# A change to a kernel

A Trainium2 kernel in raw Bass. Each change is traced through the code before it is run; then its result is given, and at the end why.

## The inputs

From the reference program:

~~~python
D_MODEL = 2048
BATCH = 1
SEQ = 256
DEPTH = 1
HEAD_DIM = 128
N_ATTN_HEADS = 8
ATTN_WIDTH = N_ATTN_HEADS * HEAD_DIM
N_CONV_GROUPS = 8
CONV_CH = N_CONV_GROUPS * HEAD_DIM
MIX_WIDTH = ATTN_WIDTH + CONV_CH
IN_COLS = 3 * ATTN_WIDTH + 2 * CONV_CH
CONV_K = 31
MOBA_BLOCK = 256
MOBA_TOPK = 3
Q_CHUNK = 128
D_FF = -(-8 * D_MODEL // (3 * 256)) * 256
N_MOD = 6
RMS_EPS = 1e-6
LN_EPS = 1e-5
NEG_INF = -1e30
CTX_LEN = 256
GRID_W = 64
N_MIXERS = 3
MIXER_NA = 0
MIXER_GMLP = 1
MIXER_CONV = 2
NA_HEADS = 16
HEAD_DIM_2 = D_MODEL // NA_HEADS
WIN_H = 8
WIN_W = 16
QROWS = 2
GM_WIDTH = 2 * D_MODEL
GM_GROUPS = 16
GM_GROUP_DIM = GM_WIDTH // GM_GROUPS
GM_CHUNK = 128
FFN_DIM = 5504
EPS = 1e-6
_drawn_inputs = setup_inputs
def setup_inputs(seed=0):
    out = dict(first_inputs(seed))
    for name, value in second_inputs(seed + 1).items():
        if name != "x":
            out[name + "_2"] = value
    return out
def setup_inputs(seed=0):
    import zlib
    import numpy as np
    out = dict(_drawn_inputs(seed))
    spreads = {}
    factors = {'mix_pre_g': 8.0,
     'mix_post_g': 8.0,
     'conv_b': 5.942,
     'conv_ln_g': 8.0,
     'conv_ln_b': 8.0,
     'ffn_pre_g': 7.252,
     'ffn_post_g': 8.0,
     'norm_mix_g_2': 8.0,
     'b_ada_2': 3.362,
     'na_q_g_2': 8.0,
     'na_k_g_2': 8.0,
     'na_rpb_2': 8.0,
     'ffn_conv_b_2': 42.974,
     'norm_ffn_g_2': 8.0}
    for name, (base, spread) in spreads.items():
        noise = np.random.default_rng([zlib.crc32(name.encode()), seed]).standard_normal(out[name].shape)
        drawn = base * np.exp(spread * noise) if base else spread * noise
        out[name] = __import__('jax').numpy.asarray(drawn.astype(out[name].dtype))
    for name, factor in factors.items():
        out[name] = (out[name] * factor).astype(out[name].dtype)
    return out
~~~

## The kernel

This version passes the check below. Parts that the changes do not touch are left out, as marked.

~~~python
from contextlib import ExitStack
import concourse.bass as bass
from concourse import mybir
F32 = mybir.dt.float32
F32R = mybir.dt.float32r
ALU = mybir.AluOpType
ACT = mybir.ActivationFunctionType
AX = mybir.AxisListType.X
P = 128
D = 2048
KD = D // P
SEQ = 256
NT = SEQ // P
HD = 128
C = 512
GH = C // HD
TILE = 1024
RING = 4
CT = KD * C // TILE
H1 = 8
TAPS = 31
FF1 = 5632
# ... lines 23 to 38 left out
T_FF1 = T_OUT1 + 2 * KD
T_DOWN1 = T_FF1 + 2 * NCH * CT
T_QKV2 = T_DOWN1 + 2 * (FF1 // P)
T_OUT2 = T_QKV2 + 12 * CT
T_FF2 = T_OUT2 + 2 * KD
T_DOWN2 = T_FF2 + 2 * NCH * CT
T_END = T_DOWN2 + 2 * (FF2 // P)
UNITS = 2 * KD
def program(nc, ins, out):
    ctx = ExitStack()
    with ctx:
# ... lines 50 to 61 left out
        h_hi, h_lo = h_both[:, 0, :, :], h_both[:, 1, :, :]
# ... lines 63 to 67 left out
        acc0 = at("acc0", [P, D], 112 * KB)
        acc1 = at("acc1", [P, D], 120 * KB)
        ff = at("ff", [P, 48, SEQ], 128 * KB)
        hc_hi = at("hc_hi", [P, KD, SEQ], 144 * KB, F32R)
        hc_lo = at("hc_lo", [P, KD, SEQ], 160 * KB, F32R)
# ... lines 73 to 89 left out
        diag = at("diag", [P, 4, P], E + 24 * KB)
        ctx_n = [at("ctx_n0", [P, D], E + 8 * KB), at("ctx_n1", [P, D], E - 4 * KB)]
# ... lines 92 to 107 left out
        junk_h = at("junk_h", [P, TILE], E + 4 * KB)
        out_bufs = (at("gy_o", [P, NT, TILE], 144 * KB), at("scr_o", [P, NT, TILE], 168 * KB))
        down_bufs = (at("gy_d", [P, NT, TILE], 32 * KB), at("scr_d", [P, NT, TILE], 48 * KB))
        h_f = at("h_f", [P, 2, C], E + 20 * KB)
# ... lines 112 to 122 left out
        ident = at("ident", [P, P], S0)
        ones = at("ones", [P, P], S0 + 512)
# ... lines 125 to 129 left out
        cols = at("cols", [P, 10, KD], S0 + 4064)
        stat = at("stat", [P, 64], S0 + 4704)
# ... lines 132 to 136 left out
        ps = ctx.enter_context(nc.psum_tensor("ps", [P, 8, C], F32))
        table_d = nc.dram_tensor("rpb_table", (H2 * DR, GRID, LANES), F32, kind="Internal").ap()
        skew_d = nc.dram_tensor("rpb_skewed", (GRID, H2 * DR, GRID), F32, kind="Internal").ap()
        TABLE_PARTS = 8
        TABLE_ROWS = H2 * DR // TABLE_PARTS
        TABLE_DMAS = H2 + 2 * TABLE_PARTS + 1
        def sem(name):
            return ctx.enter_context(nc.semaphore(name))
# ... lines 145 to 147 left out
        tile_used = sem("tile_used")
# ... lines 149 to 158 left out
        ada_used = sem("ada_used")
# ... lines 160 to 171 left out
        tr_done = [sem(f"tr_done{i}") for i in range(2)]
        tr_free = [sem(f"tr_free{i}") for i in range(2)]
# ... lines 174 to 176 left out
        xn_ready = sem("xn_ready")
        hhi_ready = sem("hhi_ready")
        hlo_ready = sem("hlo_ready")
        sig_ready = sem("sig_ready")
        conv_step = sem("conv_step")
# ... lines 182 to 187 stand in the diff
        sq_ready = sem("sq_ready")
        sq_read = sem("sq_read")
        later_done = sem("later_done")
        half_read = sem("half_read")
        half_squares = sem("half_squares")
        x_half = sem("x_half")
# ... lines 194 to 209 left out
        x_ready = sem("x_ready")
        dve_step = sem("dve_step")
        act_step = sem("act_step")
# ... lines 213 to 219 stand in the diff
            m += n
        USE0 = {"a0": 0, "k1": 1, "gate1": 3, "qkv2": 3 + NCH, "gate2": 11 + NCH}
        USE1 = {"g": 0, "v1": 2, "up1": 4, "kc2": 4 + NCH, "up2": 8 + NCH}
        USE2 = {"a1": 0, "q1": 1, "ff1": 3, "qkv2": 3 + NCH}
        F_OUT1, F_DOWN1 = 0, KD
        F_OUT2 = F_DOWN1 + 2 * (FF1 // P)
        F_DOWN2 = F_OUT2 + KD
        ORDER1 = [*range(GH), *range(H1, KD), *range(GH, H1)]
        ORDER2 = list(range(KD))
# ... lines 229 to 234 stand in the diff
        PER_GROUP = 2 * GH
        CONV_ROUNDS = [(tap, 0, 4) for tap in range(TAPS)] + [(tap, 4, 6) for tap in range(TAPS)]
# ... lines 237 to 440 left out
            def link(ins_):
                steps[0] += 1
                ins_.then_inc(pool_step, 1)
                pool.wait_ge(pool_step, steps[0])
# ... lines 445 to 543 left out
        def _(act):
            steps = [0]
            def link(ins_):
                steps[0] += 1
                ins_.then_inc(act_step, 1)
                act.wait_ge(act_step, steps[0])
            def hi(T, j):
                s = j % RING
                act.wait_ge(raw_landed[s], T * (16 // RING) + 16 * (j // RING + 1))
                act.wait_ge(tile_used, T + j + 1)
                act.activation(w_hi[:, s, :], raw[:, s, :], ACT.Copy).then_inc(hi_ready, 1)
# ... lines 555 to 563 left out
            act.wait_ge(tr_done[0], 1)
            act.activation(cact[:, :], ps[:, 6, 0:48], ACT.Silu).then_inc(cact_ready, 1)
            act.activation(vecs[:, :], ps[:, 6, 0:112], ACT.Copy).then_inc(tr_free[0], 2)
            link(act.activation(stat[:, 63:64], ones[:, 0:1], ACT.Copy))
            def row_squares(ss, src, n, hold=None):
                if hold is not None:
                    act.wait_ge(*hold)
                act.activation(junk[:, :], src, ACT.Square, accum_out=stat[:, 32 + n % 4:33 + n % 4]).then_inc(ss_ready, 1)
# ... lines 572 to 595 stand in the diff
                row_squares(t, x[:, NT - 1 - t, :], t)
            act.wait_ge(tr_done[1], 1)
            act.activation(cvec[:, :], ps[:, 7, 0:24 + H1 * TAPS], ACT.Copy).then_inc(tr_free[1], 1)
            act.wait_ge(tr_done[1], 2)
            act.activation(fcw[:, :, :], ps[:, 7, 0:344].rearrange("p (t r) -> p t r", t=4), ACT.Copy).then_inc(tr_free[1], 1)
# ... lines 601 to 703 left out
            def half_stats(norm, phase, ts=(1, 0)):
                if norm is None:
                    return
                for t in ts:
                    if norm:
                        y = ps[:, 4 * t:4 * t + 2, :].rearrange("p b n -> p (b n)")
                        link(act.activation(junk_h[:, :], y, ACT.Square, accum_out=stat[:, 44 + t:45 + t]))
                        act.activation(stat[:, 46 + t:47 + t], stat[:, 44 + t:45 + t], ACT.Identity,
                                       scale=1.0 / D, bias=eps_rms[:, :]).then_inc(half_squares, 1)
                    else:
                        x_first(phase, t)
            def y_stat(n, t):
                y = ps[:, 4 * t + 2:4 * t + 4, :].rearrange("p b n -> p (b n)")
                link(act.activation(junk_h[:, :], y, ACT.Square, accum_out=stat[:, 48 + t:49 + t]))
                act.activation(stat[:, 36 + n % 4:37 + n % 4], stat[:, 48 + t:49 + t], ACT.Sqrt,
                               scale=1.0 / D, bias=stat[:, 46 + t:47 + t]).then_inc(std_ready, 1)
            def x_first(phase, t):
                act.wait_ge(x_half, 2 * phase + 2 - t)
                link(act.activation(junk_h[:, :], x[:, t, 0:TILE], ACT.Square, accum_out=stat[:, 50 + t:51 + t]))
                link(act.activation(stat[:, 52 + t:53 + t], stat[:, 50 + t:51 + t], ACT.Identity,
                                    scale=1.0 / D, bias=eps_rms[:, :]))
            def x_stat(n, phase, t):
                act.wait_ge(x_ready, 2 * phase + 2 - t)
# ... lines 727 to 748 stand in the diff
                    stage_hi(o_first(m)[0], order[m])
            def out_rest(T0, order, norm, phase):
                act.activation(stat[:, 61:62], ones[:, 0:1], ACT.Sqrt)
# ... lines 752 to 759 left out
            for i in range(2):
# ... lines 761 to 801 left out
                for g in range(H1):
                    act.wait_ge(ln_ready, g // 2 + 1)
                    act.activation(ff[:, 8 + g, :], ff[:, 8 + g, :], ACT.Silu,
                                   scale=cvec[:, H1 + g:H1 + g + 1], bias=cvec[:, 2 * H1 + g:2 * H1 + g + 1])\
                        .then_inc(silu_done, 1)
                act.wait_ge(silu_done, H1)
                attention(PER_GROUP, M["att1"], NT, lambda h: slice(GH + h, GH + h + 1),
# ... lines 809 to 816 stand in the diff
                def one(m, k):
                    hi(T0, m)
# ... lines 819 to 863 left out
            for t in range(NT):
                act.dma_start(ctx_n[t][:, :], ins["ctx_2"][0, t * P:(t + 1) * P, :]).then_inc(ctx_landed, 16)
            def ctx_stats(o):
                if o == 4:
# ... lines 868 to 879 stand in the diff
                SQ = i * 3 + 1
                def squares(b, n):
                    act.wait_ge(sq_read, SQ + n)
                    act.activation(p_t[:, :, :], ps[:, 2 * b:2 * b + 2, :], ACT.Square).then_inc(sq_ready, 1)
                    act.wait_ge(head_ss, i * 3 + (n + 1))
                    act.activation(stat[:, 16:24], stat[:, 8:16], ACT.Sqrt, scale=1.0 / HD,
                                   bias=eps_rms[:, :]).then_inc(head_std, 1)
# ... lines 887 to 927 left out
            attention(3 * PER_GROUP + UNITS1, M["att2"], 2 * NT, lambda h: slice(3 * GH + h, 3 * GH + h + 1),
# ... lines 929 to 935 stand in the diff
                act.activation(z_of[pair][:, 0:groups, :], ps[:, 4 * pair:4 * pair + groups, SEQ:2 * SEQ], ACT.Copy)\
                    .then_inc(zlo_ready, 1)
            def middle_tap(pair, col, groups):
                for g in range(groups):
                    act.activation(conv_t[:, g, :], z_of[pair][:, g, :], ACT.Identity,
                                   scale=fcw[:, 1, bass.ds(col + g, 1)],
                                   bias=fcw[:, 3, bass.ds(col + g, 1)]).then_inc(cv_ready, 1)
# ... lines 943 to 981 left out
        def _(dve):
            steps = [0]
            def link(ins_, off=0):
                steps[0] += 1
                ins_.then_inc(dve_step, 1)
                dve.wait_ge(dve_step, off + steps[0])
            def lo(T, j):
                s = j % RING
                dve.wait_ge(hi_ready, T + (j + 1))
                dve.tensor_tensor(w_lo[:, s, :], raw[:, s, :], w_hi[:, s, :].bitcast(F32), ALU.subtract).then_inc(lo_ready, 1)
            def unit(n, k, half, vec, acc, then_ctx=None):
# ... lines 993 to 995 left out
                ins_ = dve.scalar_tensor_tensor(out=a, in0=ada[:, half, :], scalar=cact[:, bass.ds(k + vec * KD, 1)],
                                                in1=a, op0=ALU.mult, op1=ALU.add)
                if then_ctx is not None:
                    a2 = then_ctx[:, half * TILE:(half + 1) * TILE]
                    ins_ = dve.scalar_tensor_tensor(out=a2, in0=ada[:, half, :], scalar=cact[:, bass.ds(k + 2 * KD, 1)],
# ... lines 1001 to 1008 left out
            def clear(acc):
                dve.memset(acc[:, :], 0.0).then_inc(acc_clear, 1)
# ... lines 1011 to 1020 left out
            def gate_rows(M_, post=None):
                for c in range(4):
                    b = c % 2
                    dve.wait_ge(tr_done[b], M_ + c // 2 + 1)
                    dst = acc0[:, c * C:(c + 1) * C]
                    if post is not None:
                        ins_ = dve.tensor_tensor(dst, ps[:, 6 + b, :], post[:, c * C:(c + 1) * C], ALU.mult)
                    else:
                        ins_ = dve.tensor_copy(dst, ps[:, 6 + b, :])
                    ins_.then_inc(tr_free[b], 1)
            def rows_rstd(n):
                dve.wait_ge(std_ready, n + 1)
                r = stat[:, 40 + n % 4:41 + n % 4]
                link(dve.reciprocal(r, stat[:, 36 + n % 4:37 + n % 4]))
                return r
# ... lines 1036 to 1059 stand in the diff
            for n in range(8):
                e, t = n // 2, 1 - n % 2
# ... lines 1062 to 1065 left out
            def shift_of(q):
                b, m_ = sums_bank(q)
                idx, k = (1, 3)[q >= 8], sums_of(q)[1] * 4
# ... lines 1069 to 1230 left out
                def beside(u):
                    mixer_lo(T + 3 * CT + u + 3)
                    conv_sums(conv_rounds(u))
                    conv_taps()
# ... lines 1235 to 1237 left out
            def half_gated(norm, phase, bufs, ts=(1, 0)):
                gy = bufs[0]
                for t in ts:
                    if norm:
                        dve.wait_ge(half_squares, 2 * phase + 2 - t)
                    y = ps[:, 4 * t:4 * t + 2, :].rearrange("p b n -> p (b n)")
                    dve.tensor_tensor(gy[:, t, :], y, acc0[:, 0:TILE], ALU.mult).then_inc(half_read, 1)
                if not norm:
                    for t in ts:
# ... lines 1247 to 1281 stand in the diff
                    out_tile(T0, F0, order, m)
                    if m == KD + RING + 1:
                        half_gated(norm, phase, out_bufs)
                    units(m)
# ... lines 1286 to 1296 left out
            for g in range(0, H1, 2):
                dve.tensor_tensor(cv[:, g:g + 2, :], cv[:, g:g + 2, :], rstd_ln[:, :].unsqueeze(1).to_broadcast([P, 2, SEQ]),
                                  ALU.mult).then_inc(ln_ready, 1)
            def beside_out1(u):
                out_tile(T_OUT1, F_OUT1, ORDER1, BESIDE + 1 + u)
                if u in SC2_ATT:
                    scale_unit(SC2_LN + 2 + SC2_ATT.index(u))
            def later_sc2(m):
                if m in SC2_OUT:
                    scale_unit(SC2_LN + 2 + len(SC2_ATT) + m - SC2_OUT[0])
# ... lines 1307 to 1314 stand in the diff
                    for n in range(CT):
                        lo(T, n + 3)
                        units(i, n)
# ... lines 1318 to 1405 left out
            def d_g1_middle(m):
                if m in G1_MIDDLE:
                    u = G1_MIDDLE.index(m)
                    unit(UNITS * 8 + 8 + u, (8 + u) // 2, u % 2, 1, acc1)
            def d_bias(i, j):
                if j == 3:
# ... lines 1412 to 1431 stand in the diff
            QKV2_LINKS = 3 + 3 * PER_GROUP
            def qkv2(i, looped, shift=0, sec=0, following=True):
                T = T_QKV2 + i * (3 * CT)
                Mb = i * 7 + (M["qkv2"] + shift)
# ... lines 1436 to 1482 left out
            out_tile(T_OUT2, F_OUT2, ORDER2, BESIDE)
            softmax(3 * PER_GROUP + UNITS1, M["att2"], 2 * NT, bias_t, 3 * (32 * GH),
# ... lines 1485 to 1492 stand in the diff
            def z_sum(pair, i, groups=GH):
                dve.wait_ge(zlo_ready, 2 * i + (pair + 1))
                z = z_of[pair][:, 0:groups, :]
                dve.tensor_tensor(z, ps[:, 4 * pair:4 * pair + groups, 0:SEQ], z, ALU.add).then_inc(pair_free[pair], 1)
# ... lines 1497 to 1563 left out
                dve.wait_ge(ff_ready, 2 * NCH + 1)
            K = FF2 // P
# ... lines 1566 to 1572 stand in the diff
            pe.sem_inc(tile_used, RING)
            pe.sem_inc(ada_used, 2 + 4 * UNITS)
            pe.sem_inc(ut_done, 1)
            for s in pair_free:
                pe.sem_inc(s, 1)
# ... lines 1578 to 1594 stand in the diff
                            pe.matmul(o, hi_[:, k, a], wl, start=False, stop=False)
                            mm = pe.matmul(o, lo_[:, k, a], wh, start=False, stop=(k == KD - 1))
# ... lines 1597 to 1611 stand in the diff
                if j == 0:
                    pe.wait_ge(pair_free[pair], use + 1)
                for kk in range(2):
                    k = 2 * j + kk
                    for g in range(width // P):
# ... lines 1617 to 1620 left out
                        mm = pe.matmul(o, w_lo[:, s, a], h_hi[:, k, :], start=False,
                                       stop=(k == KD - 1 and (g % 2 == 1 or g == width // P - 1)))
                mm.then_inc(tile_used, 1)
            def wide_tile(T, j0, j, part, use, width=C):
                s = (j0 + j) % RING
                pe.wait_ge(lo_ready, T + (j0 + j + 1 + RING))
                if j == 0:
                    pe.wait_ge(pair_free[part], use + 1)
                for kk in range(2):
                    k = 2 * j + kk
                    for g in range(width // P):
                        a = slice(kk * width + g * P, kk * width + (g + 1) * P)
                        pe.matmul(ps[:, 4 * part + g, :].rearrange("p (a n) -> p a n", a=2), w_hi[:, s, a],
                                  h_both[:, :, k, :], start=(k == 0), stop=False)
                        mm = pe.matmul(ps[:, 4 * part + g, 0:SEQ], w_lo[:, s, a], h_hi[:, k, :], start=False,
                                       stop=(k == KD - 1))
                mm.then_inc(tile_used, 1)
# ... lines 1638 to 1650 left out
            def sum_columns(acc, m_, bank=6):
                for b in range(2):
                    bank_free(b, m_)
                    for k in range(8):
                        kk = 8 * b + k
                        mm = pe.matmul(ps[:, bank + b, k:k + 1], acc[:, kk * P:(kk + 1) * P], ones[:, 0:1],
                                       start=True, stop=True)
                    mm.then_inc(tr_done[b], 1)
            def sum_rows(m_, acc=acc0):
                for c in range(4):
                    b = c % 2
# ... lines 1662 to 1688 stand in the diff
            pe.wait_ge(vec_landed, 16 * 7)
            pe.transpose(ps[:, 6, 0:112], st_vec[:, :], ident[0:112, 0:112]).then_inc(tr_done[0], 2)
            def group(g):
                q, kg_ = g // 4, g % 4
                slot = slot_of(g)
                b, m_ = sums_bank(q)
                if kg_ == 0:
                    pe.wait_ge(tr_free[b], m_)
# ... lines 1697 to 1885 left out
            for g in range(H1):
                mm = pe.matmul(ps[:, 7, 0:SEQ], mean1[:, :], sq_ln[:, g * SEQ:(g + 1) * SEQ], start=(g == 0), stop=(g == H1 - 1))
            mm.then_inc(tr_done[1], 1)
            out_first(T_OUT1, F_OUT1, None, range(1, 2))
            attention(PER_GROUP, M["att1"], NT, qkv_written, lambda u: out_tile(T_OUT1, F_OUT1, BESIDE + u), tight=True)
            def second_scale():
                pe.wait_ge(half_read, 2)
                pe.wait_ge(half_squares, 2)
# ... lines 1894 to 1900 stand in the diff
                    for t in range(NT):
                        mm = pe.transpose(ps[:, bank + g // 2, (g % 2 * NT + t) * P:(g % 2 * NT + t + 1) * P],
                                          u_tok[:, t, g * P:(g + 1) * P], ident[:, :])
                mm.then_inc(ut_done, 1)
            def gate_up_1(start_, end):
                with pe.Fori(start_, end) as i:
                    T = T_FF1 + CT + i * (2 * CT)
                    def middle():
# ... lines 1909 to 1953 left out
            def first_scale():
                pe.wait_ge(ada_used, 2 + 8 * UNITS)
                pe.wait_ge(pair_free[2], USE2["ff1"] + NCH + 1)
# ... lines 1957 to 1959 left out
            K = FF1 // P
            down_phase(T_DOWN1, F_DOWN1, K, M["lat"], ((0, USE0["gate1"] + NCH), (2, USE2["ff1"] + NCH - 1)),
                       (1, USE1["up1"] + NCH),
# ... lines 1963 to 1975 stand in the diff
                def q_columns():
                    pe.wait_ge(pair_free[2], i * 2 + (USE2["qkv2"] + 2))
                    to_columns(nat_a, Mb)
                def k_columns():
                    pe.wait_ge(pair_free[0], i * 2 + (USE0["qkv2"] + 2))
# ... lines 1981 to 1983 left out
                def v_written():
# ... lines 1985 to 1991 stand in the diff
                              lambda u: chunk_tile(T, 3 * CT, u, [(*lat, 2, i * 2 + (USE2["qkv2"] + 2))]))
            with pe.Fori(0, 2) as i:
                qkv2(i)
            pe.wait_ge(ada_used, 2 + 10 * UNITS)
            sum_columns(acc1, M["b_sh2"])
            qkv2(2, 1)
            qkv2(3, 1, False)
            out_first(T_OUT2, F_OUT2, ((0, USE0["qkv2"] + 8), (2, USE2["qkv2"] + 8)), range(2))
            attention(3 * PER_GROUP + UNITS1, M["att2"], 2 * NT, none, lambda u: out_tile(T_OUT2, F_OUT2, BESIDE + u), tight=True)
# ... lines 2001 to 2007 stand in the diff
                sum_rows(M["b_g2"])
            for start_, end in ((0, 4), (4, 5), (5, NCH - 2)):
                with pe.Fori(start_, end) as i:
                    T = T_FF2 + CT + i * (2 * CT)
                    if start_ == 5:
                        for b in range(2):
                            pe.wait_ge(tr_free[b], M["end"])
# ... lines 2015 to 2028 left out
def kernel(**inputs):
# ... lines 2030 to 2034 left out
    for name in _INS:
        a = np.ascontiguousarray(inputs[name])
        arrays[f"in_{name}"] = a
        ins[name] = nc.dram_tensor(f"in_{name}", a.shape, mybir.dt.from_np(a.dtype), kind="ExternalInput").ap()
# ... lines 2039 to 2042 left out
~~~

## The check

Each version is built for the chip and then run in the instruction-level simulator with its race detector on. The run must end, and the outputs must be finite and agree with the reference within bounds. A version can fail by a data race, a semaphore race, a deadlock, NaN or inf, wrong values, a read of memory that it has not written, or a refusal by the build. The simulator fills memory that was never written with NaN and refuses most reads of bytes that still belong to an earlier tile. The race detector takes semaphore waits and drains, with what follows from them, as order. Queue order serves between TensorE's matmuls and transposes, except in the row-tile case below; on another engine it does not order a compute instruction's write after an earlier compute instruction's read, whatever the distance. It also counts as data races, when nothing orders them, two engines on one PSUM bank and 32-partition quadrant, reads included; two matmuls from different row tiles of one tiling mode into one bank and quadrant; and two Pool instructions in which different Q7 cores both read or both write the same 16 partitions, the cores being counted from each operand's start partition. A wait on an engine's compute instruction covers its earlier compute instructions. Most reads of SBUF or PSUM bytes last written under another tensor's name are refused, padding included.

## Change 1, to the kernel above

~~~diff
--- before.py
+++ after.py
@@ -182,6 +182,10 @@
         conv_prod = sem("conv_prod")
         conv_add = sem("conv_add")
         std_ready = sem("std_ready")
+        g1_sums = sem("g1_sums")
+        g1_read = sem("g1_read")
+        ctx_std = sem("ctx_std")
+        ctx_scaled = sem("ctx_scaled")
         head_ss = sem("head_ss")
         head_std = sem("head_std")
         dev_ready = sem("dev_ready")
@@ -213,7 +217,7 @@
         M, m = {}, 0
         for name, n in (("vec", 2), ("start", 8), ("a_g1", 4), ("a_sh2", 2), ("att1a", 4), ("a_sh2b", 2),
                         ("ln", 1), ("att1", 4), ("a_sc2", 1), ("x2", 4), ("a_g2", 2),
-                        ("b_sh1", 2), ("b_sc1", 2), ("lat", 4), ("ctx", 4), ("b_g1", 2),
+                        ("b_sh1", 2), ("b_sc1", 2), ("lat", 4), ("ctx", 4),
                         ("qkv2", 14), ("b_sh2", 1), ("qkv2b", 10), ("att2", 4), ("b_sc2", 1), ("x7", 4),
                         ("b_g2", 2), ("end", 0)):
             M[name] = m
@@ -229,6 +233,8 @@
         BESIDE = 3
         G1_MIDDLE = (44, 45, 46, 47, 50, 52, 54, 56, 57, 58)
         PH_OUT1, PH_DOWN1, PH_OUT2, PH_DOWN2 = range(4)
+        ROWS_TURN = ((1, 0), (1, 1), (0, 0), (0, 1), (1, 2), (0, 2), (1, 3), (0, 3))
+        ROWS_PLAIN = tuple((1 - o, e) for e in range(4) for o in range(NT))
         def down_parts(K):
             return K // 4, -(-K // 4) + 4
         UNITS1 = 16
@@ -572,24 +578,32 @@
                 act.wait_ge(ss_ready, ss + 1)
                 act.activation(stat[:, 36 + n % 4:37 + n % 4], stat[:, 32 + n % 4:33 + n % 4], ACT.Sqrt,
                                scale=1.0 / D, bias=eps_rms[:, :]).then_inc(std_ready, 1)
-            def modulated(n0, m_, e, idx):
-                for o in range(NT):
-                    t = NT - 1 - o
-                    n = n0 + 2 * e + o
-                    act.wait_ge(tr_done[t], m_ + e + 1)
-                    if n >= 2:
-                        act.wait_ge(hlo_ready, n - 1)
-                    for k in range(4):
-                        kk = 4 * e + k
-                        s = act.activation(h_f[:, o, k * P:(k + 1) * P], ps[:, 6 + t, k * P:(k + 1) * P], ACT.Identity,
-                                           scale=cols[:, idx, kk:kk + 1], bias=cols[:, idx + 1, kk:kk + 1])
-                    s.then_inc(tr_free[t], 1)
-            def first_chunk(T, n0, m_, idx, extra=lambda n: None):
-                modulated(n0, m_, 0, idx)
+            def modulated(n0, m_, s_, order, idx):
+                e, b, n = order[s_][1], 1 - s_ % 2, n0 + s_
+                act.wait_ge(tr_done[b], m_ + s_ // 2 + 1)
+                if n >= 2:
+                    act.wait_ge(hlo_ready, n - 1)
+                for k in range(4):
+                    kk = 4 * e + k
+                    s = act.activation(h_f[:, s_ % 2, k * P:(k + 1) * P], ps[:, 6 + b, k * P:(k + 1) * P], ACT.Identity,
+                                       scale=cols[:, idx, kk:kk + 1], bias=cols[:, idx + 1, kk:kk + 1])
+                s.then_inc(tr_free[b], 1)
+            def ctx_modulated(e):
+                for b in range(2):
+                    act.wait_ge(tr_done[b], M["ctx"] + e + 1)
+                    act.wait_ge(hlo_ready, 24 + 2 * e + b - 1)
+                    for k in range(2):
+                        kk = 4 * e + 2 * b + k
+                        s = act.activation(h_f[:, b, k * SEQ:(k + 1) * SEQ], ps[:, 6 + b, k * SEQ:(k + 1) * SEQ], ACT.Identity,
+                                           scale=cols[:, 6, kk:kk + 1], bias=cols[:, 7, kk:kk + 1])
+                    s.then_inc(tr_free[b], 1)
+            def first_chunk(T, n0, m_, idx):
+                for s_ in (0, 1):
+                    modulated(n0, m_, s_, ROWS_PLAIN, idx)
                 for n in range(CT):
                     if n < 3:
-                        modulated(n0, m_, n + 1, idx)
-                    extra(n)
+                        for s_ in (2 * n + 2, 2 * n + 3):
+                            modulated(n0, m_, s_, ROWS_PLAIN, idx)
                     hi(T, n + 3)
             act.wait_ge(x_landed, 16)
             for t in range(NT):
@@ -727,22 +741,37 @@
                 link(act.activation(junk_h[:, :], x[:, t, TILE:D], ACT.Square, accum_out=stat[:, 54 + t:55 + t]))
                 act.activation(stat[:, 36 + n % 4:37 + n % 4], stat[:, 54 + t:55 + t], ACT.Sqrt,
                                scale=1.0 / D, bias=stat[:, 52 + t:53 + t]).then_inc(std_ready, 1)
-            def boundary(n, phase, Tend, norm):
-                if norm:
-                    act.wait_ge(later_done, phase + 1)
-                    act.wait_ge(half_squares, 2 * phase + 2)
-                    y_stat(n, 1)
-                    x_first(phase, 1)
-                    act.wait_ge(tile_used, Tend + RING)
-                    y_stat(n + 1, 0)
-                    n += 2
+            def boundary(n, phase, Tend):
                 x_stat(n, phase, 1)
                 hi(Tend, 0)
-                if norm:
-                    x_first(phase, 0)
                 hi(Tend, 1)
                 x_stat(n + 1, phase, 0)
                 hi(Tend, 2)
+            def turn(n, phase, Tend, n0, m_, idx, beside=lambda n: None):
+                def rows(s_):
+                    modulated(n0, m_, s_, ROWS_TURN, idx)
+                act.wait_ge(later_done, phase + 1)
+                act.wait_ge(half_squares, 2 * phase + 2)
+                y_stat(n, 1)
+                hi(Tend, 0)
+                x_first(phase, 1)
+                x_stat(n + 1, phase, 1)
+                act.wait_ge(tile_used, Tend + RING)
+                y_stat(n + 2, 0)
+                hi(Tend, 1)
+                rows(0)
+                x_first(phase, 0)
+                rows(1)
+                hi(Tend, 2)
+                x_stat(n + 3, phase, 0)
+                hi(Tend, 3)
+                rows(2)
+                for j in range(5):
+                    rows(3 + j)
+                    hi(Tend, 4 + j)
+                for j in range(9, CT + 3):
+                    beside(j - 9)
+                    hi(Tend, j)
             def out_tile(T0, order, m):
                 hi(T0, m)
                 if m < KD:
@@ -809,8 +838,7 @@
                           lambda u: out_tile(T_OUT1, ORDER1, BESIDE + 1 + u), tight=True)
             act.wait_ge(o_used, UNITS1)
             out_rest(T_OUT1, ORDER1, True, PH_OUT1)
-            boundary(2, PH_OUT1, T_FF1, True)
-            first_chunk(T_FF1, 8, M["x2"], 2)
+            turn(2, PH_OUT1, T_FF1, 8, M["x2"], 2)
             FIRST_ROWS = (2, 3, 4)
             def down_phase(T0, F0, K, norm, phase, after_first, late=lambda o: None):
                 a, b = down_parts(K)
@@ -868,12 +896,17 @@
                     row_squares(2, ctx_n[1][:, :], 6, (ctx_landed, 16 * NT))
                 if o == 6:
                     row_squares(3, ctx_n[0][:, :], 7)
+                if o in (9, 11):
+                    t = int(o == 9)
+                    act.wait_ge(ctx_std, 2 - t)
+                    act.activation(ctx_n[t][:, :], ctx_n[t][:, :], ACT.Copy, scale=stat[:, 43 - t:44 - t]).then_inc(ctx_scaled, 1)
             def last_u():
                 columns_of_u(NCH - 1, 6)
                 act.wait_ge(pair_free[2], USE2["ff1"] + NCH + 1)
             down_phase(T_DOWN1, F_DOWN1, FF1 // P, True, PH_DOWN1, last_u, ctx_stats)
-            boundary(8, PH_DOWN1, T_QKV2, True)
-            first_chunk(T_QKV2, 16, M["lat"], 4, lambda n: modulated(24, M["ctx"], n - 4, 6) if n >= 4 else None)
+            turn(8, PH_DOWN1, T_QKV2, 16, M["lat"], 4, ctx_modulated)
+            for e in range(2, 4):
+                ctx_modulated(e)
             def qkv2(i, shift=0, following=True):
                 T = T_QKV2 + i * (3 * CT)
                 Mb = i * 7 + (M["qkv2"] + shift)
@@ -929,7 +962,7 @@
                       lambda u: out_tile(T_OUT2, ORDER2, BESIDE + 1 + u), tight=True)
             act.wait_ge(o_used, UNITS1 + 32)
             out_rest(T_OUT2, ORDER2, False, PH_OUT2)
-            boundary(12, PH_OUT2, T_FF2, False)
+            boundary(12, PH_OUT2, T_FF2)
             first_chunk(T_FF2, 32, M["x7"], 8)
             def z_low(pair, T, groups):
                 chunk_wait(T, (pair + 1) * CT)
@@ -1036,24 +1069,28 @@
             def make_diag(n, slot):
                 r = rows_rstd(n)
                 dve.tensor_scalar(diag[:, slot, :], ident[:, :], r, None, ALU.mult).then_inc(xn_ready, 1)
-            def split(n0, m_, e, hi_, lo_):
-                for o in range(NT):
-                    t = NT - 1 - o
-                    n = n0 + 2 * e + o
-                    f = h_f[:, o, :].rearrange("p (k n) -> p k n", k=4)
-                    at_ = (slice(None), slice(4 * e, 4 * e + 4), slice(t * P, (t + 1) * P))
-                    dve.wait_ge(tr_free[t], m_ + e + 1)
-                    dve.tensor_copy(hi_[at_], f).then_inc(hhi_ready, 1)
-                    dve.wait_ge(hhi_ready, n + 1)
-                    dve.tensor_tensor(lo_[at_], f, hi_[at_].bitcast(F32), ALU.subtract).then_inc(hlo_ready, 1)
-            def first_chunk(T, n0, m_, units, extra=lambda n: None):
-                split(n0, m_, 0, h_hi, h_lo)
+            def split(n, b, m_, at_, f, hi_, lo_):
+                dve.wait_ge(tr_free[b], m_)
+                dve.tensor_copy(hi_[at_], f).then_inc(hhi_ready, 1)
+                dve.wait_ge(hhi_ready, n + 1)
+                dve.tensor_tensor(lo_[at_], f, hi_[at_].bitcast(F32), ALU.subtract).then_inc(hlo_ready, 1)
+            def split_rows(n0, m_, s_, order):
+                t, e = order[s_]
+                split(n0 + s_, 1 - s_ % 2, m_ + s_ // 2 + 1, (slice(None), slice(4 * e, 4 * e + 4), slice(t * P, (t + 1) * P)),
+                      h_f[:, s_ % 2, :].rearrange("p (k n) -> p k n", k=4), h_hi, h_lo)
+            def split_ctx(e):
+                for b in range(2):
+                    k = 4 * e + 2 * b
+                    split(24 + 2 * e + b, b, M["ctx"] + e + 1, (slice(None), slice(k, k + 2), slice(0, SEQ)),
+                          h_f[:, b, :].rearrange("p (k n) -> p k n", k=2), hc_hi, hc_lo)
+            def first_chunk(T, n0, m_):
+                for s_ in (0, 1):
+                    split_rows(n0, m_, s_, ROWS_PLAIN)
                 for n in range(CT):
                     if n < 3:
-                        split(n0, m_, n + 1, h_hi, h_lo)
-                    extra(n)
+                        for s_ in (2 * n + 2, 2 * n + 3):
+                            split_rows(n0, m_, s_, ROWS_PLAIN)
                     lo(T, n + 3)
-                    units(n)
             dve.wait_ge(const_ready, 2)
             make_diag(0, 1)
             make_diag(1, 0)
@@ -1247,35 +1284,61 @@
                         dve.wait_ge(half_read, 2 * phase + 2 - t)
                         xt = x[:, t, 0:TILE]
                         dve.tensor_tensor(xt, xt, gy[:, t, :], ALU.add).then_inc(x_half, 1)
-            def update(t, phase, bufs, norm, n=0):
-                gy, scr = bufs
+            def gated(t, scr):
                 y = ps[:, 4 * t + 2:4 * t + 4, :].rearrange("p b n -> p (b n)")
-                if norm:
-                    r = rows_rstd(n)
-                    dve.wait_ge(half_read, 2 * phase + 2)
-                    xt = x[:, t, 0:TILE]
-                    dve.scalar_tensor_tensor(out=xt, in0=gy[:, t, :], scalar=r, in1=xt, op0=ALU.mult, op1=ALU.add)\
-                        .then_inc(x_half, 1)
-                    link(dve.scalar_tensor_tensor(out=scr[:, t, :], in0=y, scalar=r, in1=acc0[:, TILE:D],
-                                                  op0=ALU.mult, op1=ALU.mult))
-                else:
-                    link(dve.tensor_tensor(scr[:, t, :], y, acc0[:, TILE:D], ALU.mult))
+                return dve.tensor_tensor(scr[:, t, :], y, acc0[:, TILE:D], ALU.mult)
+            def update(t, phase, bufs):
+                scr = bufs[1]
+                link(gated(t, scr))
                 xt = x[:, t, TILE:D]
                 dve.tensor_tensor(xt, xt, scr[:, t, :], ALU.add).then_inc(x_ready, 1)
-            def boundary(n, phase, Tend, bufs, norm):
+            def boundary(n, phase, Tend, bufs):
                 dve.wait_ge(later_done, phase + 1)
-                update(1, phase, bufs, norm, n)
+                update(1, phase, bufs)
                 dve.wait_ge(tile_used, Tend + RING)
-                update(0, phase, bufs, norm, n + 1)
+                update(0, phase, bufs)
                 if phase == PH_DOWN2:
                     return
-                if norm:
-                    n += 2
                 make_diag(n, 1)
                 lo(Tend, 0)
                 make_diag(n + 1, 0)
                 lo(Tend, 1)
                 lo(Tend, 2)
+            def turn(n, phase, Tend, bufs, n0, m_, after=lambda: None, beside=lambda n: None):
+                gy, scr = bufs
+                def part(t, half, r):
+                    xt = x[:, t, half * TILE:(half + 1) * TILE]
+                    dve.scalar_tensor_tensor(out=xt, in0=(gy, scr)[half][:, t, :], scalar=r, in1=xt, op0=ALU.mult, op1=ALU.add)\
+                        .then_inc((x_half, x_ready)[half], 1)
+                def rows(s_):
+                    split_rows(n0, m_, s_, ROWS_TURN)
+                dve.wait_ge(later_done, phase + 1)
+                dve.wait_ge(half_read, 2 * phase + 2)
+                gated(1, scr)
+                r = rows_rstd(n)
+                part(1, 0, r)
+                part(1, 1, r)
+                lo(Tend, 0)
+                dve.wait_ge(tile_used, Tend + RING)
+                gated(0, scr)
+                make_diag(n + 1, 1)
+                r = rows_rstd(n + 2)
+                part(0, 0, r)
+                lo(Tend, 1)
+                rows(0)
+                part(0, 1, r)
+                rows(1)
+                lo(Tend, 2)
+                make_diag(n + 3, 0)
+                lo(Tend, 3)
+                rows(2)
+                for j in range(5):
+                    rows(3 + j)
+                    lo(Tend, 4 + j)
+                after()
+                for j in range(9, CT + 3):
+                    beside(j - 9)
+                    lo(Tend, j)
             def out_rest(T0, F0, order, norm, phase, units=lambda m: None):
                 units(BESIDE + PER_GROUP)
                 for m in range(BESIDE + 1 + PER_GROUP, 2 * KD):
@@ -1307,8 +1370,7 @@
             softmax(PER_GROUP, M["att1"], NT, causal, None, beside_out1, tight=True)
             out_rest(T_OUT1, F_OUT1, ORDER1, True, PH_OUT1, later_sc2)
             scale_cols(M["a_sc2"], 2, 64, 4)
-            boundary(2, PH_OUT1, T_FF1, out_bufs, True)
-            first_chunk(T_FF1, 8, M["x2"], lambda n: None)
+            turn(2, PH_OUT1, T_FF1, out_bufs, 8, M["x2"])
             def gate_up_1(start, end, units):
                 with dve.Fori(start, end) as i:
                     T = T_FF1 + CT + i * (2 * CT)
@@ -1412,20 +1474,22 @@
                     dve.wait_ge(acc_bias[1], 48)
             def d_ctx(m):
                 d_g1_middle(m)
-                if m == FF1 // P + RING + 7:
-                    make_diag(6, 3)
-                    make_diag(7, 2)
+                if m in (FF1 // P + RING + 6, FF1 // P + RING + 8):
+                    n = 6 + int(m == FF1 // P + RING + 8)
+                    dve.wait_ge(std_ready, n + 1)
+                    dve.reciprocal(stat[:, 36 + n:37 + n], stat[:, 32 + n:33 + n]).then_inc(ctx_std, 1)
             a, b = down_parts(FF1 // P)
             down_phase(T_DOWN1, F_DOWN1, FF1 // P,
                        [(1, 5, d_sc1), (5, 6, d_sc1_cols), (6, 7, d_bias), (7, a, d_g1(0, 7)),
                         (b, 2 * (FF1 // P) // RING, d_g1(8 + len(G1_MIDDLE), b))], True, PH_DOWN1, d_ctx)
-            boundary(8, PH_DOWN1, T_QKV2, down_bufs, True)
-            def ctx_rows(n):
-                if n >= 4:
-                    split(24, M["ctx"], n - 4, hc_hi, hc_lo)
-            first_chunk(T_QKV2, 16, M["lat"], lambda n: None, ctx_rows)
-            gate_rows(M["b_g1"])
-            clear(acc1)
+            def b_g1_rows():
+                for c in range(4):
+                    dve.wait_ge(g1_sums, c + 1)
+                    dve.tensor_copy(acc0[:, c * C:(c + 1) * C], ps[:, c, :]).then_inc(g1_read, 1)
+                clear(acc1)
+            turn(8, PH_DOWN1, T_QKV2, down_bufs, 16, M["lat"], b_g1_rows, split_ctx)
+            for e in range(2, 4):
+                split_ctx(e)
             dve.wait_ge(acc_bias[1], 64)
             dve.wait_ge(norm_landed, 32)
             dve.tensor_copy(stat[:, 62:63], stat[:, 63:64]).then_inc(sq_read, 1)
@@ -1485,8 +1549,8 @@
                     lambda u: out_tile(T_OUT2, F_OUT2, ORDER2, BESIDE + 1 + u), tight=True)
             scale_cols(M["b_sc2"], 8, 96)
             out_rest(T_OUT2, F_OUT2, ORDER2, False, PH_OUT2)
-            boundary(12, PH_OUT2, T_FF2, out_bufs, False)
-            first_chunk(T_FF2, 32, M["x7"], lambda n: None)
+            boundary(12, PH_OUT2, T_FF2, out_bufs)
+            first_chunk(T_FF2, 32, M["x7"])
             clear(acc0)
             dve.wait_ge(acc_bias[0], 32)
             dve.tensor_copy(stat[:, 62:63], stat[:, 63:64]).then_inc(ff_ready, 1)
@@ -1566,7 +1630,7 @@
             a, b = down_parts(K)
             down_phase(T_DOWN2, F_DOWN2, K, [(1, a, lambda i, j: None), (b, 2 * K // RING, lambda i, j: None)],
                        False, PH_DOWN2, after_first=last_taps)
-            boundary(14, PH_DOWN2, T_END, down_bufs, False)
+            boundary(14, PH_DOWN2, T_END, down_bufs)
         @block.tensor
         def _(pe):
             pe.sem_inc(lo_ready, RING)
@@ -1578,17 +1642,19 @@
             def bank_free(b, m_):
                 if not (isinstance(m_, int) and m_ == 0):
                     pe.wait_ge(tr_free[b], m_)
-            def chunk_tile(T, j0, j, targets, width=C, early=False):
+            def chunk_tile(T, j0, j, targets, width=C, early=False, ts=range(NT), ready=None):
                 s = (j0 + j) % RING
                 pe.wait_ge(lo_ready, T + (j0 + j + 1 + RING))
                 for (hi_, lo_, pair, use) in targets:
                     if j == 0:
                         pe.wait_ge(pair_free[pair], use + 1)
+                    if ready is not None and hi_ is hc_hi:
+                        pe.wait_ge(hlo_ready, ready)
                     for kk in range(2):
                         k = 2 * j + kk
                         wh = w_hi[:, s, kk * width:(kk + 1) * width]
                         wl = w_lo[:, s, kk * width:(kk + 1) * width]
-                        for t in range(NT):
+                        for t in ts:
                             o = ps[:, 2 * pair + t, 0:width]
                             a = slice(t * P, (t + 1) * P)
                             pe.matmul(o, hi_[:, k, a], wh, start=(k == 0), stop=False)
@@ -1597,15 +1663,16 @@
                     if early:
                         mm.then_inc(early_done, 1)
                         early = False
-                mm.then_inc(tile_used, 1)
-            def chunk(T, j0, targets, width=C, middle=None, last=None):
+                if 0 in ts:
+                    mm.then_inc(tile_used, 1)
+            def chunk(T, j0, targets, width=C, middle=None, last=None, rows_ready=None):
                 for j in range(CT):
                     if j == 4 and middle is not None:
                         middle()
                     if j == CT - 1 and last is not None:
                         chunk_tile(T, j0, j, last, width, True)
                     else:
-                        chunk_tile(T, j0, j, targets, width)
+                        chunk_tile(T, j0, j, targets, width, ready=None if rows_ready is None else rows_ready + j // 2 * 2 + 2)
             def columns_tile(T, j0, j, pair, use, width=C):
                 s = (j0 + j) % RING
                 pe.wait_ge(lo_ready, T + (j0 + j + 1 + RING))
@@ -1662,27 +1729,48 @@
                     bank_free(b, m_ + c // 2)
                     pe.matmul(ps[:, 6 + b, :], ones[:, :], acc[:, c * C:(c + 1) * C], start=True, stop=True)\
                         .then_inc(tr_done[b], 1)
-            def scaled_rows(src, slot, m_, e, xn):
-                for o in range(NT):
-                    t = NT - 1 - o
-                    pe.wait_ge(xn_ready, xn + o + 1)
-                    bank_free(t, m_ + e)
-                    for k in range(4):
-                        kk = 4 * e + k
-                        mm = pe.matmul(ps[:, 6 + t, k * P:(k + 1) * P], src(t)[:, kk * P:(kk + 1) * P],
-                                       diag[:, slot + t, :], start=True, stop=True)
-                    mm.then_inc(tr_done[t], 1)
-            def first_chunk(T, tile, m_, xn, n0, extra=lambda j: None):
-                rows = lambda e: scaled_rows(lambda t: x[:, t, :], 0, m_, e, xn)
-                rows(0)
-                rows(1)
+            def rows(m_, s_, order, xn):
+                (t, e), b = order[s_], 1 - s_ % 2
+                pe.wait_ge(xn_ready, xn + 2 - t)
+                bank_free(b, m_ + s_ // 2)
+                for k in range(4):
+                    kk = 4 * e + k
+                    mm = pe.matmul(ps[:, 6 + b, k * P:(k + 1) * P], x[:, t, kk * P:(kk + 1) * P], diag[:, t, :],
+                                   start=True, stop=True)
+                mm.then_inc(tr_done[b], 1)
+            def first_chunk(T, tile, m_, xn, n0):
+                for s_ in range(4):
+                    rows(m_, s_, ROWS_PLAIN, xn)
                 for j in range(CT):
                     if j == 1 or j == 3:
-                        rows(2 + j // 2)
-                    extra(j)
+                        for s_ in (3 + j, 4 + j):
+                            rows(m_, s_, ROWS_PLAIN, xn)
                     if j % 2 == 0:
                         pe.wait_ge(hlo_ready, n0 + j + 2)
                     tile(T, 0, j)
+            def turn(T, target, m_, xn, n0, between=lambda: None, beside=lambda j: None):
+                def tile(j, ts):
+                    if len(ts) < NT:
+                        pe.wait_ge(hlo_ready, n0 + ROWS_TURN.index((ts[0], j // 2)) + 1)
+                    else:
+                        pe.wait_ge(hlo_ready, n0 + j // 2 * 2 + 2)
+                    chunk_tile(T, 0, j, [target], ts=ts)
+                def more(s_):
+                    rows(m_, s_, ROWS_TURN, xn)
+                more(0)
+                more(1)
+                for j in range(3):
+                    tile(j, (1,))
+                more(2)
+                tile(3, (1,))
+                more(3)
+                between()
+                for j in range(RING):
+                    tile(j, (0,))
+                    more(4 + j)
+                for j in range(RING, CT):
+                    tile(j, range(NT))
+                    beside(j - RING)
             lat = (h_hi, h_lo)
             con = (hc_hi, hc_lo)
             pe.wait_ge(const_ready, 2)
@@ -1894,7 +1982,7 @@
                 pe.wait_ge(ada_used, 2 + 5 * UNITS)
                 sum_columns(acc_s, M["a_sc2"], 4)
             out_rest(T_OUT1, F_OUT1, M["a_sc2"], second_scale)
-            first_chunk(T_FF1, lambda *a: chunk_tile(*a, [(*lat, 0, USE0["gate1"])]), M["x2"], 2, 8)
+            turn(T_FF1, (*lat, 0, USE0["gate1"]), M["x2"], 2, 8)
             def columns_of_u(i, bank):
                 pe.wait_ge(pair_free[1], i + (USE1["up1"] + 2))
                 for g in range(GH):
@@ -1963,13 +2051,21 @@
                        [(1, 5, first_scale), (5, (K - 1) // RING, none), (-(-(K + 1) // RING), (2 * K - RING) // RING, none)],
                        last_u)
             def ctx_rows(e):
-                scaled_rows(lambda t: ctx_n[t], 2, M["ctx"], e, 4)
-            first_chunk(T_QKV2, lambda *a: chunk_tile(*a, [(*lat, 2, USE2["qkv2"])]), M["lat"], 6, 16,
-                        lambda j: ctx_rows(j - 5) if j >= 5 else None)
-            ctx_rows(3)
-            pe.wait_ge(hlo_ready, 32)
-            pe.wait_ge(ada_used, 2 + 9 * UNITS)
-            sum_rows(M["b_g1"], acc1)
+                pe.wait_ge(ctx_scaled, NT)
+                for b in range(2):
+                    bank_free(b, M["ctx"] + e)
+                    for k in range(2):
+                        kk = 4 * e + 2 * b + k
+                        for t in range(NT):
+                            mm = pe.transpose(ps[:, 6 + b, (k * NT + t) * P:(k * NT + t + 1) * P],
+                                              ctx_n[t][:, kk * P:(kk + 1) * P], ident[:, :])
+                    mm.then_inc(tr_done[b], 1)
+            def b_g1_sums():
+                pe.wait_ge(ada_used, 2 + 9 * UNITS)
+                for c in range(4):
+                    pe.matmul(ps[:, c, :], ones[:, :], acc1[:, c * C:(c + 1) * C], start=True, stop=True).then_inc(g1_sums, 1)
+            turn(T_QKV2, (*lat, 2, USE2["qkv2"]), M["lat"], 4, 16, b_g1_sums, ctx_rows)
+            pe.wait_ge(g1_read, 4)
             def qkv2(i, shift=0, following=True):
                 T = T_QKV2 + i * (3 * CT)
                 Mb = i * 7 + (M["qkv2"] + shift)
@@ -1985,7 +2081,7 @@
                     pe.wait_ge(pair_free[0], i * 2 + (USE0["qkv2"] + 3))
                 both_k = [(*lat, 0, i * 2 + USE0["qkv2"]), (*con, 1, i + USE1["kc2"])]
                 both_v = [(*lat, 2, i * 2 + (USE2["qkv2"] + 1)), (*con, 0, i * 2 + (USE0["qkv2"] + 1))]
-                chunk(T, CT, both_k, middle=q_columns, last=both_k)
+                chunk(T, CT, both_k, middle=q_columns, last=both_k, rows_ready=24)
                 chunk(T, 2 * CT, both_v, middle=k_columns, last=both_v[::-1])
                 if following:
                     attention(i * PER_GROUP + UNITS1, Mb + 3, 2 * NT, v_written,
@@ -2001,7 +2097,7 @@
             pe.wait_ge(ada_used, 2 + 11 * UNITS)
             sum_columns(acc1, M["b_sc2"])
             out_rest(T_OUT2, F_OUT2, M["x7"])
-            first_chunk(T_FF2, lambda *a: wide_tile(*a, 0, USE0["gate2"]), M["x7"], 8, 32)
+            first_chunk(T_FF2, lambda *a: wide_tile(*a, 0, USE0["gate2"]), M["x7"], 6, 32)
             def second_gate(i):
                 pe.wait_ge(ada_used, 2 + 12 * UNITS)
                 pe.wait_ge(pair_free[1], i + (USE1["up2"] + 2))
~~~

### Trace

1. The hunks, in order.
 - Semaphores g1_sums, g1_read, ctx_std and ctx_scaled are added. The M entry "b_g1" (2) goes. ROWS_TURN and ROWS_PLAIN are added.
 - ACT: `modulated` works per step with h_f slot s_%2. `ctx_modulated` is new. `boundary` loses its norm branch. `turn` is new (banks 4t+2, 4t+3, bank 6+b, stat 36..55). ctx_n is scaled in place.
 - DVE: `split` is rewritten; `split_rows`, `split_ctx`, `gated` and `turn` are new. Context reciprocals go to stat 42 and 43. `b_g1_rows` copies banks 0..3 to acc0.
 - PE: `chunk_tile` gets ts and ready. `rows` and `turn` are new. Context rows are transposes. `b_g1_sums` writes banks 0..3. `rows_ready=24` is added, and xn becomes 4 and 6.

2. Counts of xn_ready. Two diags at the start give 2. Turn one makes diags n+1=3 and n+3=5, giving 3 and 4. PE waits `xn + 2 - t` = 3 for t=1 and 4 for t=0. The context diags are gone, so turn two gives 5, 6 (xn=4) and boundary 12 gives 7, 8 (xn=6). These agree.

3. std_ready in turn one: ACT makes n = 2, 3, 4, 5 (y1, x1, y0, x0). DVE takes them in that order from stat 38, 39, 36, 37. Context is 6 and 7, then turn two is 8..11 and boundary is 12, 13. These agree.

4. Context scaling. DVE reads stat[32+6]=38 and writes stat 42. ACT at o=9 has t=1, waits ctx_std 1 and uses 43-1=42. At o=11 it has t=0, waits 2 and uses 43. The earlier Square read of ctx_n lies behind ctx_std through std_ready. The mapping of o to m is left out; if o = m-K-RING, the middle range ends at o=11, and the reciprocals at o=6 and 8 precede 9 and 11.

5. Could the turn deadlock through `if 0 in ts: tile_used`? CT=8 and the ring has 4 slots. hi(Tend,3) needs Tend+4, which the finished phase gives. hi(Tend,4) needs the t=0 pass of tile 0. That pass needs hlo n0+3, made by DVE rows(2), which follows ACT rows(2) and PE more(2). more(2) needs xn+2; make_diag(n+3) follows part(0,1) and rows(1), both fed by PE more(0) and more(1). ACT rows(0) precedes x_first(0), while DVE part(0,0) precedes DVE rows(0), so no cycle forms. Middle: hi(6) needs tile 2 (t=0), hence hlo n0+4, already given by rows(3). Last: hi(10) needs tile 6, which needs hlo n0+8 and lo(6). PE runs ctx_rows(0) before tile 5, and ACT's ctx_modulated(0) precedes hi(9). It closes.

6. Row readiness. Tile 2 with t=1 waits index((1,1))+1=2; tile 2 with t=0 waits 4; tiles 4 and 5 wait 6; tiles 6 and 7 wait 8. All match ROWS_TURN. h_f reuse waits n-1, which is the completion of split n-2, also for n=24 (23).

7. Context layout. A bank holds (k*2+t)*128, so k*256 per column block; `split_ctx` writes k..k+2 with 256 columns. Ready is 24+2(j//2)+2. Tile 7 goes through `last` without a ready, but tile 6 has already waited 32. Transposes are F32 into F32 PSUM, which is legal.

8. `b_g1_sums` writes banks 0..3 after more(3). That waited on make_diag(n+3), hence after DVE gated(0) and ACT y_stat(n+2,0), x_stat(n+3). The matmuls of pair 2 are in banks 4, 5. acc0 is overwritten after g1_sums, which follows that xn wait, so gated(0)'s read is covered. acc1 is cleared after g1_sums reaches 4. PE waits g1_read 4 before using banks 0..3 again. Closed.

9. `gated(1, scr)` has no link; does part(1,1) read scr too soon? rows_rstd(n) links a reciprocal in between, and a wait on an engine's compute instruction covers its earlier compute ones. The link in make_diag(n+1) does the same for gated(0). Closed for SBUF.

10. What orders `gated` against ACT in PSUM? The removed `update` with norm began `r = rows_rstd(n)`, whose `dve.wait_ge(std_ready, n + 1)` came before the read of y. The new DVE turn reads:
 `dve.wait_ge(later_done, phase + 1)`, `dve.wait_ge(half_read, 2 * phase + 2)`, `gated(1, scr)`, then `r = rows_rstd(n)`.
 gated(1) reads `ps[:, 6:8, :]`. ACT's turn does `act.wait_ge(later_done, phase + 1)`, `act.wait_ge(half_squares, 2 * phase + 2)`, `y_stat(n, 1)`. y_stat also reads `ps[:, 4 * t + 2:4 * t + 4, :]`, banks 6 and 7, all 128 partitions.

11. Is there an indirect order? half_read comes from DVE's own half_gated. half_squares comes from ACT's earlier half_stats, and reaching 2 says nothing of y_stat. later_done releases both engines together. ACT waits on nothing that gated(1) or a later DVE instruction increments before y_stat(n,1). DVE meets std_ready 3 only after gated(1) is issued. So neither precedes the other: with phase 0, ACT Square over banks 6, 7 and DVE tensor_tensor over banks 6, 7 are unordered.

12. The t=0 pair repeats it. Both wait `tile_used, Tend + RING`; ACT does y_stat(n+2,0) on banks 2, 3 and DVE does gated(0) on banks 2, 3, while rows_rstd(n+2) comes later. The Trainium skill's PSUM page says that ScalarE and VectorE accesses of one bank and quadrant at once collide, reads against reads included. In half_gated, by contrast, norm still waits half_squares before its read.

13. Weighing: counts, ring and context data close. The unordered PSUM reads in the first turn exist on every schedule, and both engines leave the same wait together. The forecast is a data race by PSUM bank conflict on banks 6 and 7 in the turn after out1, before any value could matter.

Verdict before the run: it fails with a data race (chance of passing: 4 in 100).

### Result

The version failed with a data race.

~~~text
PsumBankConflict: PSUM bank conflict (core 0): DVE READ(ps) and the earlier Activation READ(ps) both use PSUM bank 6, partitions 0-31, and nothing orders them: the earlier instruction is Activation instruction #444 and engine DVE is only synchronized with Activation instructions through #443.
Prior Instruction I-3784 : ACT Activation wait:S[half_squares]>=2 out=[dt.float32@junk_h_101_set:[[1024, 128], [1, 1024]], dt.float32@stat_128_set+49:[[64, 128], [1, 1]]] in=[dt.float32@ps_set+3072:[[4096, 128], [1, 1024]], 0, 1, 0] func=ActivationFunctionType.Square  update:S[act_step]++1
Current Instruction I-6712 : DVE TensorTensor wait:S[half_read]>=2 out=[dt.float32@scr_o_103_set+1024:[[2048, 128], [1, 1024]]] in=[dt.float32@ps_set+3072:[[4096, 128], [1, 1024]], dt.float32@acc0_61_set+1024:[[2048, 128], [1, 1024]]] op=AluOpType.mult 
~~~

## Trying a fix

Steps 10 to 12 found this fault. I-3784 is the Square of `y_stat(n, 1)` and I-6712 is `gated(1, scr)`; both read banks 6 and 7. The latter waits only `half_read` 2. Each `gated` must follow its `y_stat` through `std_ready`; banks 2 and 3 need it too. Likely, `down_bufs` lies inside `h_both`, so the split must also follow both parts.

~~~diff
--- before.py
+++ after.py
@@ -1315,4 +1315,5 @@
                 dve.wait_ge(later_done, phase + 1)
                 dve.wait_ge(half_read, 2 * phase + 2)
+                dve.wait_ge(std_ready, n + 1)
                 gated(1, scr)
                 r = rows_rstd(n)
@@ -1321,11 +1322,13 @@
                 lo(Tend, 0)
                 dve.wait_ge(tile_used, Tend + RING)
+                dve.wait_ge(std_ready, n + 3)
                 gated(0, scr)
                 make_diag(n + 1, 1)
                 r = rows_rstd(n + 2)
                 part(0, 0, r)
+                part(0, 1, r)
                 lo(Tend, 1)
+                dve.wait_ge(x_ready, 2 * phase + 2)
                 rows(0)
-                part(0, 1, r)
                 rows(1)
                 lo(Tend, 2)
~~~

Counts `n + 1` and `n + 3` of `std_ready` are the Sqrt of `y_stat` for t=1 and t=0, each behind its Square, so banks 6, 7 and then 2, 3 are ordered. ACT reaches both without waiting on the `gated` they release. The `x_ready` count is the one `x_stat` uses and adds no cycle. Left-out addresses and the unprinted mapping of o in the context scaling, neither yet run, are the main remaining risk. Chance of passing: 70 in 100.

The patched version passed the check.

The pass confirms the two `std_ready` waits, which order both `gated` reads in both turns. The patched version was not run on a chip. "must follow its `y_stat` through `std_ready`" is too strong: only the Square reads PSUM, and any order between it and `gated` would serve. The move of `part(0, 1, r)` and the `x_ready` wait, both in the second hunk, rest on a guess at the left-out address of `h_both`; no run tested them alone. They add order beyond the reported fault, and `rows(0)` no longer stands ahead of `part(0, 1, r)`. The printed lines show no other place.

## Why change 1 failed

The rule, from the Trainium skill's PSUM page, is that two engines on one PSUM bank and quadrant need an order, reads included. Before the change, `rows_rstd` at the head of `update` with norm protected these lines.

The result on a chip could be wrong: the page reports that such overlapping reads raise PSUM_COLLISION, and that colliding readers mostly get wrong data. No chip run of this kernel is shown.

The trace in hindsight. The forecast of the trace was right, decided by steps 10 and 11. Step 5 has one inexact phrase: `part(0, 1, r)` takes nothing from PE's more(0) or more(1) and in the failing version only stands behind `rows(0)` in DVE's order, so the absence of a cycle still holds. Step 4 rested on left-out lines for the mapping of o to m, and said so. "Closed for SBUF" in step 9 goes too far: the step checks only that `scr` is written before it is read, and not whether the writes of `rows(0)` to `h_hi` and `h_lo` could reach `scr` before `part(0, 1, r)` reads it, which turns on the left-out address of `h_both`. The t=0 pair of step 12 is not named in the message; by the code it is the same fault, and the patched version orders it with the second wait. The pass also supports the counts and the context layout in the simulator, as the patch leaves those lines alone. The ring closes there with the patched order of `rows(0)` and `part(0, 1, r)`.

To carry over. When a reordering issues a PSUM access before the semaphore wait that used to precede it, check whether that wait was also the only order against another engine's access, read or write, to the same bank and quadrant.
